# A change to a kernel

A Trainium2 kernel in Tile. Each change is traced through the code before it is run; then its result is given, and at the end why.

## The inputs

From the reference program:

~~~python
D_MODEL = 1024
BATCH = 1
SEQ = 512
DEPTH = 1
N_ATTN_HEADS = 8
HEAD_DIM = 64
ATTN_WIDTH = N_ATTN_HEADS * HEAD_DIM
N_CONV_GROUPS = 8
CONV_GROUP_DIM = 64
CONV_WIDTH = N_CONV_GROUPS * CONV_GROUP_DIM
CONV_KSIZE = 3
D_FF = 2816
Q_BLOCK = 128
N_SUBLAYERS = 3
N_MOD = 3
EPS = 1e-6
FFN_RES_WEIGHT = 0.5
MIX_IN_WIDTH = 3 * CONV_WIDTH + 3 * ATTN_WIDTH + 2 * D_MODEL
CHUNK = 64
PLE_DIM = 256
GMLP_GROUPS = 8
GMLP_GROUP_DIM = 128
GMLP_WIDTH = GMLP_GROUPS * GMLP_GROUP_DIM
GMLP_BLOCK = 128
FOX_HEADS = 16
FOX_HEAD_DIM = 64
FOX_WIDTH = FOX_HEADS * FOX_HEAD_DIM
CONV_WIDTH_2 = 3
N_BRANCH = 2
IN_COLS = 2 * GMLP_WIDTH + 3 * FOX_WIDTH + FOX_HEADS + N_BRANCH * D_MODEL
_drawn_inputs = setup_inputs
def setup_inputs(seed=0):
    out = dict(first_inputs(seed))
    for name, value in second_inputs(seed + 1).items():
        if name != "x":
            out[name + "_2"] = value
    return out
def setup_inputs(seed=0):
    import zlib
    import numpy as np
    out = dict(_drawn_inputs(seed))
    spreads = {}
    factors = {'norm1_g': 8.0,
     'norm2_g': 6.278,
     'b_merge': 8.0,
     'norm3_g': 45.82,
     'norm_mix_g_2': 4.313,
     'gmlp_ln_g_2': 8.0,
     'gmlp_ln_b_2': 8.0,
     'norm_ffn_g_2': 12.215,
     'conv_b_2': 12.459,
     'norm_ple_g_2': 200.0,
     'norm_final_g_2': 22.534,
     'gmlp_b_s_2': 3.014,
     'p_2': 8.0,
     'w_ple_2': 8.0,
     'w_ple_gate_2': 8.0}
    for name, (base, spread) in spreads.items():
        noise = np.random.default_rng([zlib.crc32(name.encode()), seed]).standard_normal(out[name].shape)
        drawn = base * np.exp(spread * noise) if base else spread * noise
        out[name] = __import__('jax').numpy.asarray(drawn.astype(out[name].dtype))
    for name, factor in factors.items():
        out[name] = (out[name] * factor).astype(out[name].dtype)
    return out
~~~

## The kernel

This version passes the check below. Parts that the changes do not touch are left out, as marked.

~~~python
from contextlib import ExitStack, nullcontext
import concourse.bass as bass
import concourse.tile as tile
from concourse import mybir
from concourse.masks import make_identity
from concourse._compat import with_exitstack
F32 = mybir.dt.float32
F32R = mybir.dt.float32r
AF = mybir.ActivationFunctionType
ALU = mybir.AluOpType
P = 128
D = 1024
S = 512
KT = D // P
NB = S // P
FF = 2816
NF = FF // P
EPS = 1e-6
NEG = -1e30
@with_exitstack
def kernel_body(
    ctx: ExitStack, tc: tile.TileContext,
# ... lines 23 to 27 left out
):
    nc = tc.nc
    PSUM = bass.MemoryType.PSUM
    const = ctx.enter_context(tc.tile_pool(name="const", bufs=1))
    wp = ctx.enter_context(tc.tile_pool(name="wp", bufs=2))
    hp = ctx.enter_context(tc.tile_pool(name="hp", bufs=1))
    up = ctx.enter_context(tc.tile_pool(name="up", bufs=KT))
    sp = ctx.enter_context(tc.tile_pool(name="sp", bufs=2))
    ps = ctx.enter_context(tc.tile_pool(name="ps", bufs=4, space=PSUM))
    dr = ctx.enter_context(tc.tile_pool(name="dr", bufs=1, space=bass.MemoryType.DRAM))
    def mm_bank(shape=(P, S)):
        return ps.tile(list(shape), F32, tag="mm", name="mm_ps", bufs=3)
    def z_bank(shape=(P, S)):
        return ps.tile(list(shape), F32, tag="z", name="z_ps")
    def o_bank():
        return ps.tile([P, S], F32, tag="po", name="po_ps", bufs=1)
    ident = const.tile([P, P], F32, name="ident")
    make_identity(nc, ident)
    ones_col = const.tile([P, 1], F32, name="ones_col")
    nc.gpsimd.memset(ones_col, 1.0)
    mhalf = const.tile([P, NB], F32, name="mhalf")
    nc.gpsimd.memset(mhalf, -0.5)
    cols_a = const.tile([P, 88], F32, name="cols_a")
    cols_b = const.tile([P, 120], F32, name="cols_b")
    cols_c = const.tile([P, 132], F32, name="cols_c")
    modc = const.tile([P, 72], F32, name="modc")
    gmod_t = const.tile([P, 3, KT], F32, name="gmod")
    gate_t = const.tile([P, 3, KT], F32, name="gate")
    csil = const.tile([P, KT], F32, name="csil")
    gcomb = const.tile([P, KT], F32, name="gcomb")
    sel = const.tile([P, 1], F32, name="sel_col")
# ... lines 59 to 61 left out
    def set_tables(name):
        tc.keep_in_program_order(nc.scalar.preload_act_table_set(name))
    def row(ap, n):
        return ap.rearrange("(r f) -> r f", f=P)[0:n]
    with tc.tile_pool(name="stage", bufs=1) as stage:
        st_a = stage.tile([88, P], F32, name="st_a")
        st_b = stage.tile([120, P], F32, name="st_b")
        st_c = stage.tile([66, 2, P], F32, name="st_c")
        xs = stage.tile([P, NB, D], F32, name="xs")
        junk = stage.tile([P, D], F32, name="junk")
        ssx = stage.tile([P, NB], F32, name="ssx")
# ... lines 73 to 79 left out
        def raw_tile():
            return wp.tile([P, 8 * 256], F32, tag="raw", name="w_raw")
        def load_w(src, kt, n):
            raw = raw_tile()
            v = raw[:, 0:kt * n].rearrange("p (k n) -> p k n", n=n)
            nc.sync.dma_start(out=v, in_=src.rearrange("(k p) n -> p k n", p=P))
            return raw
        def load_pair(src_a, src_b, kt, n):
            raw = raw_tile()
            v = raw[:, 0:kt * 2 * n].rearrange("p (k two n) -> p k two n", two=2, n=n)
            nc.sync.dma_start(out=v[:, :, 0, :], in_=src_a.rearrange("(k p) n -> p k n", p=P))
            nc.sync.dma_start(out=v[:, :, 1, :], in_=src_b.rearrange("(k p) n -> p k n", p=P))
            return raw
        def load_stack(src_a, src_b, n):
            raw = raw_tile()
            v = raw.rearrange("p (k n) -> p k n", n=n)
            kt = src_a.shape[0] // P
            nc.sync.dma_start(out=v[:, 0:kt, :], in_=src_a.rearrange("(k p) n -> p k n", p=P))
            nc.sync.dma_start(out=v[:, kt:2 * kt, :],
                              in_=src_b.rearrange("(k p) n -> p k n", p=P))
            return raw
        def split_w(src, hi=None, lo=None):
            if hi is None:
                shape = [P, src.shape[1], src.shape[2]]
                hi, lo = (
                    wp.tile([P, 8 * P], F32R, tag=tag, name=tag, bufs=4)[
                        :, 0:shape[1] * shape[2]].rearrange("p (k n) -> p k n", n=shape[2])
                    for tag in ("whi", "wlo"))
            nc.scalar.activation(out=hi, in_=src, func=AF.Copy)
            nc.vector.tensor_tensor(out=lo, in0=src, in1=hi.bitcast(F32), op=ALU.subtract)
            return hi, lo
        def by_feature(raw, kt=KT):
            v = raw[:, 0:kt * 256].rearrange("p (k n) -> p k n", n=256)
            return [split_w(v[:, :, r * P:(r + 1) * P]) for r in range(2)]
        def by_row(raw, kt, n):
            v = raw[:, 0:kt * n].rearrange("p (k n) -> p k n", n=n)
            step = 8 * P // n
            out = []
            for k0 in range(0, kt, step):
                hi, lo = split_w(v[:, k0:k0 + step, :])
                out += [(hi[:, k, :], lo[:, k, :]) for k in range(step)]
            return out
        def proj(acc, w, u, k0=0, cols=slice(0, S)):
            whi, wlo = w
            n = len(u)
            for k in range(n):
                uhi, ulo = u[k]
                a = whi[:, k0 + k, :]
                b = wlo[:, k0 + k, :]
                nc.tensor.matmul(acc, lhsT=a, rhs=uhi[:, cols], start=k == 0, stop=False)
                nc.tensor.matmul(acc, lhsT=a, rhs=ulo[:, cols], start=False, stop=False)
                nc.tensor.matmul(acc, lhsT=b, rhs=uhi[:, cols], start=False, stop=k == n - 1)
        def proj_tok(acc, w, u, t0, c0, n):
            kt = len(u)
            for k in range(kt):
                uhi, ulo = u[k]
                a = uhi[:, t0:t0 + P]
                b = ulo[:, t0:t0 + P]
                wh = w[k][0][:, c0:c0 + n]
                wl = w[k][1][:, c0:c0 + n]
                nc.tensor.matmul(acc, lhsT=a, rhs=wh, start=k == 0, stop=False)
                nc.tensor.matmul(acc, lhsT=a, rhs=wl, start=False, stop=False)
                nc.tensor.matmul(acc, lhsT=b, rhs=wh, start=False, stop=k == kt - 1)
        def split_act(src, pool, tag, bufs=None):
            kw = {} if bufs is None else {"bufs": bufs}
            hi = pool.tile([P, S], F32R, tag=tag + "h", name=tag + "_hi", **kw)
            lo = pool.tile([P, S], F32R, tag=tag + "l", name=tag + "_lo", **kw)
            nc.scalar.activation(out=hi, in_=src, func=AF.Copy)
            nc.vector.tensor_tensor(out=lo, in0=src, in1=hi.bitcast(F32), op=ALU.subtract)
            return hi, lo
        ada_acc = [None]
        def ada_chunk(g, pool):
            q = g % 4
            v = pool.tile([P, KT, 256], F32, tag="adaw", name="ada_w")
            nc.sync.dma_start(out=v, in_=w_ada[0][:, 256 * g:256 * (g + 1)].rearrange(
                "(k p) n -> p k n", p=P))
            if q == 0:
                ada_acc[0] = pool.tile([P, 4, 256], F32, tag="ada", name="ada_acc", bufs=1)
# ... lines 158 to 171 left out
            rows = pool.tile([P, 256], F32, tag="arow", name="ada_rows", bufs=1)
# ... lines 173 to 195 left out
        def shift(sub, j):
            f = (sub * 3) * KT + j
            return modc[:, f:f + 1]
        def gmod(sub, j):
            return gmod_t[:, sub, j:j + 1]
        def gate(sub, j):
            return gate_t[:, sub, j:j + 1]
        h = [hp.tile([P, S], F32, name=f"h{j}") for j in range(KT)]
        ALL = slice(0, S)
        HALVES = (slice(0, S // 2), slice(S // 2, S))
        last_pow = [None]
        def inv_of(ss):
            n = ss.shape[1]
            v = sp.tile([P, NB], F32, tag="var", name="var")[:, 0:n]
            nc.vector.tensor_scalar(out=v, in0=ss, scalar1=1.0 / D, scalar2=EPS, op0=ALU.mult,
                                    op1=ALU.add)
            inv = sp.tile([P, NB], F32, tag="inv", name="inv", bufs=4)[:, 0:n]
            last_pow[0] = nc.gpsimd.tensor_tensor(out=inv, in0=v, in1=mhalf[:, 0:n], op=ALU.pow)
            return inv
        def bcast(inv, bank):
            pb = bank()
            for m in range(inv.shape[1]):
                nc.tensor.matmul(pb[:, m * P:(m + 1) * P],
                                 lhsT=inv[:, m:m + 1].to_broadcast([P, P]), rhs=ident,
                                 start=True, stop=True)
            return pb
        class Stat:
            def __init__(self):
                self.acc = sp.tile([P, S], F32, tag="acc", name="acc", bufs=2)
            def add(self, j, cols=ALL, scale=1.0):
                if j == 0:
                    nc.scalar.activation(out=self.acc[:, cols], in_=h[j][:, cols], func=AF.Square,
                                         scale=scale)
                    return
                sq = sp.tile([P, S], F32, tag="wk", name="sq")
                nc.scalar.activation(out=sq[:, cols], in_=h[j][:, cols], func=AF.Square,
                                     scale=scale)
                nc.vector.tensor_add(out=self.acc[:, cols], in0=self.acc[:, cols],
                                     in1=sq[:, cols])
            def total(self, cols=ALL):
                pv = z_bank()
                m0 = cols.start // P
                n = cols.stop // P - m0
                for m in range(n):
                    self.last = nc.tensor.matmul(
                        pv[:, m:m + 1], lhsT=self.acc[:, (m0 + m) * P:(m0 + m + 1) * P],
                        rhs=ones_col, start=True, stop=True)
                return pv[:, 0:n]
        def new_u():
            return [tuple(up.tile([P, S], F32R, tag=tag, name=tag) for tag in ("uh", "ul"))
                    for _ in range(KT)]
        def modulate(sub, u, pb, cols=ALL):
            for j in range(KT):
                hi, lo = (t[:, cols] for t in u[j])
                t = sp.tile([P, S], F32, tag="wk", name="ut")[:, cols]
                nc.vector.scalar_tensor_tensor(out=t, in0=h[j][:, cols], scalar=gmod(sub, j),
                                               in1=pb[:, 0:cols.stop - cols.start],
                                               op0=ALU.mult, op1=ALU.mult)
                nc.scalar.activation(out=hi, in_=t, func=AF.Identity, bias=shift(sub, j))
                nc.vector.scalar_tensor_tensor(out=lo, in0=t, scalar=shift(sub, j),
                                               in1=hi.bitcast(F32), op0=ALU.add,
                                               op1=ALU.subtract)
        def behind(nxt, j, cols):
            if nxt is None or j < KT - 1 or cols.start == 0:
                return nullcontext()
            return tc.issue_after(nxt.st.last.ins)
        class Modulated:
            def __init__(self, sub):
                self.sub = sub
                self.st = Stat()
                self.pieces = []
            def add(self, j, cols):
                self.st.add(j, cols)
                if j == KT - 1:
                    pb = bcast(inv_of(self.st.total(cols)), z_bank if self.pieces else o_bank)
                    self.pieces.append((pb, cols))
            def operand(self):
                u = new_u()
                for pb, cols in self.pieces:
                    modulate(self.sub, u, pb, cols)
                return u
        def down_tiles(src, kt, by_halves=True):
            pieces = {}
            steps = [(j, ALL) for j in range(KT)]
            if by_halves:
                steps = steps[:6] + [(j, cols) for cols in HALVES for j in range(6, KT)]
            for j, cols in steps:
                q = j // 2
                if q not in pieces:
                    pieces[q] = by_feature(load_w(src[:, 256 * q:256 * (q + 1)], kt, 256), kt)
                yield j, cols, pieces[q][j % 2]
        def scaled(j, g, u=None, cols=ALL):
            if u is None:
                u = tuple(up.tile([P, S], F32R, tag=tag, name=tag) for tag in ("uh", "ul"))
            hi, lo = (t[:, cols] for t in u)
            nc.scalar.activation(out=hi, in_=h[j][:, cols], func=AF.Copy, scale=g[:, j:j + 1])
            nc.vector.scalar_tensor_tensor(out=lo, in0=h[j][:, cols], scalar=g[:, j:j + 1],
                                           in1=hi.bitcast(F32), op0=ALU.mult, op1=ALU.subtract)
            return u
        ple_d = dr.tile([P, NB, D], F32, name="ple_d")
        pin = stage.tile([P, NB, 256], F32, name="pin")
        nc.sync.dma_start(out=pin, in_=p_2[0, 0].rearrange("(m p) e -> p m e", p=P))
        pT = []
# ... lines 299 to 305 left out
        ple = stage.tile([P, NB, D], F32, name="ple")
        def embed(m):
            for hf in range(2):
                pe = mm_bank()
                proj_tok(pe, w, pT, m * P, hf * S, S)
                nc.scalar.activation(out=ple[:, m, hf * S:(hf + 1) * S], in_=pe, func=AF.Copy)
# ... lines 312 to 333 left out
        for half in range(2):
# ... lines 335 to 338 left out
            for kind in range(2):
                c0 = kind * D + 512 * half
                pr = z_bank()
                for kk in range(2):
                    wa = stage.tile([P, 4, 512], F32, tag="wa", name="wa", bufs=4)
# ... lines 344 to 352 left out
                rows = stage.tile([P, 512], F32, tag="rows", name="rows", bufs=2)
# ... lines 354 to 383 left out
    def ffn_first(u, w_gu, w_down, sub, on_final, nxt=None, side=None, early=(), halved=False):
        with tc.tile_pool(name=f"ffn{sub}", bufs=2) as fp:
            for pi, (f0, f1) in enumerate(parts):
                ms = []
                for f in range(f0, f1):
# ... lines 389 to 394 left out
                    hi = fp.tile([P, S], F32R, tag="mh", name="m_hi", bufs=14)
                    lo = fp.tile([P, S], F32R, tag="ml", name="m_lo", bufs=14)
                    for cols in HALVES if halved and f == 0 else (ALL,):
# ... lines 398 to 402 left out
                        sg = fp.tile([P, S], F32, tag="sg", name="sg")[:, 0:n]
                        nc.scalar.activation(out=sg, in_=pg, func=AF.Silu)
                        m = fp.tile([P, S], F32, tag="m", name="m")[:, 0:n]
# ... lines 406 to 424 left out
    def side_ada(f, fp):
        for _ in range(2 if f < 6 else 1):
            if ada_left:
                ada_chunk(ada_left.pop(0), fp)
# ... lines 429 to 433 left out
    CW = 512
    with ExitStack() as mx:
        mp = mx.enter_context(tc.tile_pool(name="mix", bufs=2))
        kp = mx.enter_context(tc.tile_pool(name="mixk", bufs=1))
        negtri = kp.tile([P, P], F32R, name="negtri")
        negones = kp.tile([P, P], F32R, name="negones")
        mask_lt = kp.tile([P, P], F32, name="mask_lt")
        neg_ge = kp.tile([P, P], F32, name="neg_ge")
        tmp = kp.tile([P, P], F32, name="tmpc")
        with tc.issue_after(last_pow[0].ins):
# ... lines 444 to 454 left out
            zero = kp.tile([P, P], F32, name="zero")
            nc.gpsimd.memset(zero, 0.0)
            s_last = [tuple(kp.tile([P, 2 * P], F32R, name=f"s_last{hd}{part}")
# ... lines 458 to 461 left out
        ob = [None] * 4
        cv = [None] * 4
        with tc.tile_pool(name="conv", bufs=2) as cp, tc.tile_pool(name="att", bufs=2) as ap:
            vt = ap.tile([P, NB, CW], F32, name="vt", bufs=1)
# ... lines 466 to 473 left out
            cuts = {}
            def project(jp):
                raw = load_pair(wm[:, 1536 + jp * P:1536 + (jp + 1) * P],
                                wm[:, 2048 + jp * P:2048 + (jp + 1) * P], KT, P)
                wq, wk = by_feature(raw)
                pq = mm_bank()
                proj(pq, wq, u)
                pk = mm_bank()
                proj(pk, wk, u)
                cuts[jp] = stack_qk(nc, ap, pq, pk, 0.125, 4)
            def attend(jp):
# ... lines 485 to 487 left out
                for i in range(NB - 1, -1, -1):
                    for hd in range(2):
                        W = S - i * P
# ... lines 491 to 498 left out
                        e = ap.tile([P, S], F32, tag="e", name="e", bufs=3)[:, 0:W]
# ... lines 500 to 507 left out
                        else:
                            s_hi = ap.tile([P, W], F32R, tag=f"sh{i}{hd}", name="s_hi", bufs=1)
                            s_lo = ap.tile([P, W], F32R, tag=f"sl{i}{hd}", name="s_lo", bufs=1)
# ... lines 511 to 522 left out
                        a = ap.tile([P, W], F32, tag=f"a{i}{hd}", name="a_t", bufs=1)
# ... lines 524 to 526 left out
                for i in range(NB):
                    for hd in range(2):
                        c0 = jp * P + hd * 64
                        nc.tensor.matmul(po[64 * hd:64 * hd + 64, i * P:S],
                                         lhsT=vt[:, i, c0:c0 + 64], rhs=at[i][hd],
                                         start=i == 0, stop=i == NB - 1, skip_group_check=True)
                ob[jp] = mp.tile([P, S], F32, tag="o", name="o", bufs=4)
                nc.vector.tensor_copy(out=ob[jp], in_=po)
            taps = {}
            def conv_step(n):
# ... lines 537 to 539 left out
                for r in range(2):
# ... lines 541 to 543 left out
                    if seg == 0:
                        cc = cp.tile([P, S], F32, tag="cc", name="cc")
                        nc.scalar.activation(out=cc, in_=pc, func=AF.Copy)
                        taps[r] = cc
                    elif seg == 1:
                        vp = cp.tile([P, S + 2], F32, tag="vp", name="vp")
                        nc.gpsimd.memset(vp[:, 0:2], 0.0)
                        nc.vector.tensor_mul(out=vp[:, 2:S + 2], in0=taps[r], in1=pc)
                        y = mp.tile([P, S], F32, tag="y", name="y", bufs=4)
                        wt = [cols_b[:, 16 + 4 * k + j:17 + 4 * k + j] for k in range(3)]
                        nc.scalar.activation(out=y, in_=vp[:, 0:S], func=AF.Copy, scale=wt[0])
                        for k in (1, 2):
                            nc.vector.scalar_tensor_tensor(out=y, in0=vp[:, k:k + S],
# ... lines 557 to 563 left out
            steps = iter(range(6))
            for jp in range(4):
                if jp < 3:
                    project(jp + 1)
                attend(jp)
                for _ in range((1, 1, 2, 2)[jp]):
                    conv_step(next(steps))
        with tc.tile_pool(name="mrg", bufs=2) as gp:
            cv = [split_act(t, gp, "cv", 4) for t in cv]
            ob = [split_act(t, gp, "o", 4) for t in ob]
            mg = []
            for q in range(4):
# ... lines 576 to 578 left out
                for r in range(2):
# ... lines 580 to 584 left out
                    for br, src in ((0, cv), (1, ob)):
                        pg = mm_bank()
                        proj(pg, w[br], u)
                        sg = gp.tile([P, S], F32, tag="sg", name="sg")
# ... lines 589 to 595 left out
                        else:
                            nc.vector.tensor_add(out=sg, in0=sg, in1=tot)
                            mg.append(split_act(sg, gp, "mg", KT))
            nxt = Modulated(2)
            for j, cols, w in down_tiles(w_out[0], KT):
# ... lines 601 to 608 left out
    O_V, O_Q, O_K, O_F, O_G = 4096, 2048, 3072, 5120, 5136
    wf = const.tile([P, KT, 16], F32, name="wf")
    tc.keep_in_program_order(nc.sync.dma_start(
        out=wf, in_=wi[:, O_F:O_F + 16].rearrange("(k p) n -> p k n", p=P)))
    wfg = const.tile([P, KT, 32], F32, name="wfg")
# ... lines 614 to 617 left out
    sel16 = const.tile([P, 16], F32, name="sel16")
# ... lines 619 to 624 left out
    def end_of_first(j, cols):
        st1.add(j, cols)
        st2.add(j, cols, g_fin[:, j:j + 1])
        if u2[j] is None:
            u2[j] = tuple(up.tile([P, S], F32R, tag=tag, name=tag) for tag in ("uh", "ul"))
        scaled(j, gcomb, u2[j], cols)
    ffn_first(u, ffn2_w_gu[0], ffn2_w_down[0], 2, end_of_first, halved=True)
    u = u2
    def bcast_sb(inv, pool):
        pb = bcast(inv, o_bank)
        t = pool.tile([P, S], F32, tag="invb", name="invb", bufs=1)
        nc.scalar.activation(out=t, in_=pb, func=AF.Copy)
        return t
    set_tables("natural_log_exp_and_others")
    with ExitStack() as mx:
        with ExitStack() as ax:
            mp = mx.enter_context(tc.tile_pool(name="mix2", bufs=1, side="right"))
            m1 = [mp.tile([P, S], F32, name=f"m1_{j}") for j in range(KT)]
            zv0 = mp.tile([P, NB, 256], F32, name="zv0")
            op = ax.enter_context(tc.tile_pool(name="o2", bufs=5))
            ob = []
            with tc.tile_pool(name="att2", bufs=2) as ap:
                kp = ap
                vts = []
                pvs = {}
                def value_weights(q):
                    vts.append(op.tile([P, NB, 256], F32, tag="vo", name="vt"))
                    return by_row(load_w(wi[:, O_V + 256 * q:O_V + 256 * (q + 1)], KT, 256),
                                  KT, 256)
                def value(q, m, w):
                    pvs[m] = mm_bank()
                    proj_tok(pvs[m][:, 0:256], w, u, m * P, 0, 256)
                def value_out(q, m):
                    nc.scalar.activation(out=vts[q][:, m, :], in_=pvs.pop(m)[:, 0:256],
                                         func=AF.Copy, scale=invt[:, m:m + 1])
                w = value_weights(0)
                for m in range(2):
                    value(0, m, w)
                v1 = sp.tile([P, NB], F32, tag="var", name="v1")
                nc.vector.tensor_scalar(out=v1, in0=st1.total(), scalar1=1.0 / D, scalar2=EPS,
                                        op0=ALU.mult, op1=ALU.add)
                vt2 = sp.tile([P, NB], F32, tag="ss2", name="vt2")
# ... lines 667 to 669 left out
                invt = const.tile([P, NB], F32, name="invt")
                nc.gpsimd.tensor_tensor(out=invt, in0=vt2, in1=mhalf, op=ALU.pow)
                inv1 = sp.tile([P, NB], F32, tag="inv", name="inv1", bufs=4)
                nc.gpsimd.tensor_tensor(out=inv1, in0=v1, in1=mhalf, op=ALU.pow)
                pf = z_bank()
                for k in range(KT):
                    g = k % 4
                    nc.tensor.matmul(pf[32 * g:32 * g + 32, :], lhsT=wfg[:, k, :], rhs=h[k],
                                     start=k < 4, stop=k >= 4, skip_group_check=True)
                fg = kp.tile([P, S], F32, tag="q32", name="fg", bufs=1)
                nc.vector.tensor_copy(out=fg, in_=pf)
# ... lines 681 to 686 left out
                for m in range(NB):
                    nc.tensor.matmul(pf[:, 16 * m:16 * m + 16], lhsT=fg[:, m * P:(m + 1) * P],
                                     rhs=sel16, start=True, stop=True)
                value(0, 3, w)
                value_out(0, 3)
                mge = kp.tile([P, 1, P], F32, name="mge", bufs=1)
# ... lines 693 to 696 left out
                triu = kp.tile([P, P], F32, name="triu", bufs=1)
                ones = kp.tile([P, P], F32, name="ones", bufs=1)
                nc.gpsimd.memset(ones, 1.0)
                nc.gpsimd.affine_select(out=triu, in_=ones, pattern=[[1, P]],
                                        compare_op=ALU.is_ge, fill=0.0, base=0,
                                        channel_multiplier=-1)
                bfb = kp.tile([P, 16], F32, name="bfb", bufs=1)
                nc.gpsimd.dma_start(out=bfb, in_=b_f_2[0:1, :].to_broadcast([P, 16]))
                fl = kp.tile([P, NB, 16], F32, name="fl", bufs=1)
# ... lines 706 to 709 left out
                lf = kp.tile([P, NB, 16], F32, name="lf", bufs=1)
# ... lines 711 to 713 left out
                nc.vector.scalar_tensor_tensor(out=lf, in0=fl, scalar=0.0, in1=lf, op0=ALU.min,
                                               op1=ALU.subtract)
                pb = bcast(inv1, o_bank)
                for j in range(KT):
                    nc.vector.scalar_tensor_tensor(out=h[j], in0=h[j], scalar=g_fin[:, j:j + 1],
                                                   in1=pb, op0=ALU.mult, op1=ALU.mult)
                def values(q):
                    w = value_weights(q)
                    for m in range(NB):
                        value(q, m, w)
                        value_out(q, m)
                values(1)
                pcum = z_bank()
                for m in range(NB):
                    for b in range(m + 1):
                        nc.tensor.matmul(pcum[:, 16 * m:16 * m + 16],
                                         lhsT=triu if b == m else ones, rhs=lf[:, b, :],
                                         start=b == 0, stop=b == m)
                cum = kp.tile([P, NB, 16], F32, name="cum", bufs=1)
# ... lines 733 to 737 left out
                cumt = kp.tile([16, S], F32, name="cumt", bufs=1)
                nc.vector.tensor_copy(out=cumt, in_=pct[0:16, :])
                cum_d = dr.tile([16, S], F32, name="cum_d")
                nc.gpsimd.dma_start(out=cum_d, in_=cumt)
                values(3)
                parts_of = {}
                outs = {}
                def project(jp):
                    raw = load_pair(wi[:, O_Q + jp * P:O_Q + (jp + 1) * P],
                                    wi[:, O_K + jp * P:O_K + (jp + 1) * P], KT, P)
                    wq, wk = by_feature(raw)
                    pq = mm_bank()
                    proj(pq, wq, u)
                    q32 = ap.tile([P, S], F32, tag="q32", name="q32", bufs=1)
                    nc.vector.tensor_mul(out=q32, in0=pq, in1=invb)
                    pk = mm_bank()
                    proj(pk, wk, u)
                    k32 = ap.tile([P, S], F32, tag="k32", name="k32", bufs=1)
                    nc.vector.tensor_mul(out=k32, in0=pk, in1=invb)
                    parts_of[jp] = stack_qk(nc, ap, q32, k32, -0.125, 4)
                def scores(head):
                    qs, k1, k2 = (t[head % 2] for t in parts_of[head // 2])
                    cb = ap.tile([P, S], F32, tag="cb", name="cb")
                    nc.gpsimd.dma_start(out=cb, in_=cum_d[head:head + 1, :].to_broadcast([P, S]))
                    cm = ap.tile([P, NB, P], F32, tag="cm", name="cm")
                    nc.gpsimd.tensor_add(out=cm, in0=cb.rearrange("p (n s) -> p n s", s=P),
                                         in1=mge.to_broadcast([P, NB, P]))
                    probs = []
                    low = ap.tile([P, NB], F32, tag="low", name="low")
                    off = ap.tile([P, NB], F32, tag="off", name="off")
                    sms = ap.tile([P, NB], F32, tag="sms", name="sms")
                    for i in range(NB):
                        W = (i + 1) * P
                        N = max(W, 256)
                        z = z_bank()
                        nc.tensor.matmul(z[:, 0:N], lhsT=qs[:, i * P:W], rhs=k1[:, 0:N],
                                         start=True, stop=False)
                        nc.tensor.matmul(z[:, 0:N], lhsT=qs[:, i * P:W], rhs=k2[:, 0:N],
                                         start=False, stop=True)
                        sc = ap.tile([P, W], F32, tag=f"sc{i}", name="sc")
                        if i:
                            nc.vector.tensor_tensor_reduce(
                                out=sc[:, 0:W - P], in0=z[:, 0:W - P], in1=cb[:, 0:W - P],
                                scale=1.0, scalar=3e38, op0=ALU.add, op1=ALU.min,
                                accum_out=off[:, i:i + 1])
                        nc.vector.tensor_tensor_reduce(
                            out=sc[:, W - P:W], in0=z[:, W - P:W], in1=cm[:, i, :],
                            scale=1.0, scalar=off[:, i:i + 1] if i else 3e38, op0=ALU.add,
                            op1=ALU.min, accum_out=low[:, i:i + 1])
                        probs.append(sc)
                    peak = ap.tile([P, NB], F32, tag="peak", name="peak")
                    nc.vector.tensor_sub(out=peak, in0=cum[:, :, head], in1=low)
                    nc.vector.tensor_sub(out=peak, in0=cum[:, :, head], in1=peak)
                    for i in range(NB):
                        nc.scalar.activation(out=probs[i], in_=probs[i], func=AF.Exp,
                                             scale=-1.0, bias=peak[:, i:i + 1],
                                             accum_out=sms[:, i:i + 1])
                    return probs, sms
                def weigh(head, probs, sms):
                    jp, hd = divmod(head, 2)
                    c0 = 64 * (head % 4)
                    nc.vector.reciprocal(out=sms, in_=sms)
                    for i in range(NB):
# ... lines 801 to 803 left out
                    if hd == 0:
                        outs[jp] = o_bank()
                    po = outs[jp]
                    for b in range(NB):
                        px = z_bank()
                        W = S - b * P
                        for i in range(b, NB):
                            nc.tensor.transpose(px[:, (i - b) * P:(i - b + 1) * P],
                                                probs[i][:, b * P:(b + 1) * P], ident)
                        pT = ap.tile([P, W], F32, tag=f"pT{b}", name="pT", bufs=1)
                        if b % 2 == 0:
                            nc.scalar.activation(out=pT, in_=px[:, 0:W], func=AF.Copy)
                        else:
                            nc.vector.tensor_copy(out=pT, in_=px[:, 0:W])
                        nc.tensor.matmul(po[64 * hd:64 * hd + 64, b * P:S],
                                         lhsT=vts[head // 4][:, b, c0:c0 + 64], rhs=pT,
                                         start=b == 0, stop=b == NB - 1, skip_group_check=True)
                    if hd == 0:
                        return
                    if jp % 2 == 0:
                        outs["o"] = op.tile([P, 2, S], F32, tag="vo", name="o")
                    nc.vector.tensor_copy(out=outs["o"][:, jp % 2, :], in_=po)
                    ob.append(outs["o"][:, jp % 2, :])
                project(0)
                ready = None
                for head in range(16):
                    now = scores(head)
                    if ready is not None:
                        weigh(head - 1, *ready)
                    ready = now
                    if head % 2 == 0 and head < 14:
                        project(head // 2 + 1)
                def gate_b(j):
                    if j % 2 == 0:
                        gw[0] = by_feature(load_w(wi[:, O_G + D + P * j:O_G + D + P * (j + 2)],
                                                  KT, 256))
                    pg = mm_bank()
                    proj(pg, gw[0][j % 2], u)
                    nc.vector.tensor_mul(out=m1[j], in0=pg, in1=invb)
# ... lines 843 to 847 left out
            vp = vx.enter_context(tc.tile_pool(name="gv2", bufs=2, side="right"))
            wsr = vp.tile([P, 8, P], F32, tag="big", bufs=1, name="wsr")
            nc.gpsimd.dma_start(out=wsr, in_=gmlp_w_s_2[0].rearrange("g t s -> t g s"))
            wsT = vp.tile([P, 8, P], F32, name="wsT", bufs=1)
            for half in range(2):
                px = z_bank((P, 4, P))
                for g in range(4):
                    nc.tensor.transpose(px[:, g, :], wsr[:, 4 * half + g, :], ident)
                nc.vector.tensor_copy(out=wsT[:, 4 * half:4 * half + 4, :], in_=px)
            nc.gpsimd.memset(wsT[64:128, :, 0:64], 0.0)
            lng = vp.tile([P, D], F32, tag="big", bufs=1, name="lng")
            nc.gpsimd.dma_start(out=lng, in_=gmlp_ln_g_2[0:1, :].to_broadcast([P, D]))
            zv = vp.tile([P, NB, D], F32, name="zv", bufs=1)
            for q in range(4):
                raw = load_w(wi[:, D + 256 * q:D + 256 * (q + 1)], KT, 256)
                w = by_row(raw, KT, 256)
                for m in range(NB):
                    pv = mm_bank()
                    proj_tok(pv[:, 0:256], w, u, m * P, 0, 256)
                    nc.scalar.activation(out=zv[:, m, 256 * q:256 * (q + 1)] if q else zv0[:, m],
                                         in_=pv[:, 0:256], func=AF.Copy,
                                         scale=invt[:, m:m + 1])
            mv = vp.tile([P, NB, 2], F32, name="mv", bufs=1)
            var = vp.tile([P, NB], F32, name="lvar", bufs=1)
            rstd = vp.tile([P, NB], F32, name="rstd", bufs=1)
            for m in range(NB):
# ... lines 874 to 877 left out
                bs = vp.tile([P, 2, 6], F32, tag="bs", name="bs")
# ... lines 879 to 885 left out
                nc.vector.tensor_scalar(out=zv[:, m, :], in0=zv[:, m, :],
                                        scalar1=mv[:, m, 0:1], scalar2=rstd[:, m:m + 1],
                                        op0=ALU.subtract, op1=ALU.mult)
                nc.gpsimd.tensor_mul(out=zv[:, m, :], in0=zv[:, m, :], in1=lng)
            lnb = vp.tile([P, D], F32, tag="big", bufs=1, name="lnb")
# ... lines 891 to 893 left out
            with tc.tile_pool(name="mb2", bufs=2) as gp:
                ob = [split_act(t, gp, "o", 8) for t in ob]
                for q in range(4):
                    wb = by_feature(load_w(w_branch_b_2[0][:, 256 * q:256 * (q + 1)], KT,
                                             256))
                    for r in range(2):
                        j = 2 * q + r
                        nc.scalar.activation(out=m1[j], in_=m1[j], func=AF.Sigmoid)
                        py = mm_bank()
                        proj(py, wb[r], ob)
                        nc.vector.tensor_mul(out=m1[j], in0=m1[j], in1=py)
        with ExitStack() as gx:
            agp = gx.enter_context(tc.tile_pool(name="ga2", bufs=8))
            av = []
            with tc.tile_pool(name="gm2", bufs=2) as gp:
                bsb = gp.tile([P, 8, P], F32, name="bsb", bufs=1)
# ... lines 910 to 912 left out
                for q in range(4):
                    w = by_feature(load_w(wi[:, 256 * q:256 * (q + 1)], KT, 256))
                    for r in range(2):
# ... lines 916 to 918 left out
                        zu = gp.tile([P, S], F32, tag="zu", name="zu")
# ... lines 920 to 922 left out
                        for n in range(NB):
                            nc.tensor.matmul(pm[:, n, :], lhsT=zv[:, n, g * P:(g + 1) * P],
                                             rhs=wsT[:, g, :], start=True, stop=True)
                        mixed = gp.tile([P, NB, P], F32, tag="mixed", name="mixed")
                        nc.vector.tensor_add(out=mixed, in0=pm,
                                             in1=bsb[:, g:g + 1, :].to_broadcast([P, NB, P]))
                        nc.vector.tensor_mul(out=zu, in0=zu,
                                             in1=mixed.rearrange("p n t -> p (n t)"))
                        av.append(split_act(zu, agp, "a"))
            vx.close()
            mgp = gx.enter_context(tc.tile_pool(name="mg2", bufs=8))
            with tc.tile_pool(name="ma2", bufs=2) as gp:
                mg = []
                for q in range(4):
# ... lines 937 to 940 left out
                    for r in range(2):
# ... lines 942 to 944 left out
                        sg = gp.tile([P, S], F32, tag="sg", name="sg")
# ... lines 946 to 950 left out
                        nc.vector.tensor_add(out=sg, in0=sg, in1=m1[j])
                        mg.append(split_act(sg, mgp, "mg"))
                st = Stat()
                un = []
                for q in range(4):
                    w = by_feature(load_w(w_out_2[0][:, 256 * q:256 * (q + 1)], KT, 256))
                    for r in range(2):
# ... lines 958 to 961 left out
                        st.add(j)
                        un.append(scaled(j, g_ffn))
    u = un
    invb = bcast_sb(inv_of(st.total()), sp)
    st = Stat()
    un = [None] * KT
    def end_of_ffn(j, cols):
        st.add(j, cols)
        un[j] = scaled(j, g_ple, un[j], cols)
    with tc.tile_pool(name="ffnb", bufs=2) as fp:
        wu = w_up_2[0]
        for pi, (f0, f1) in enumerate(parts):
            ms = []
            for f in range(f0, f1):
# ... lines 976 to 979 left out
                for br in range(2):
                    pu = mm_bank()
                    proj(pu, w[br], u)
                    xp = fp.tile([P, S + 2], F32, tag="xp", name="xp")
# ... lines 984 to 986 left out
                    y = fp.tile([P, S], F32, tag=f"y{br}", name="y")
# ... lines 988 to 1008 left out
    with tc.tile_pool(name="fin", bufs=2) as fp:
        pl = fp.tile([P, NB, D], F32, name="pl", bufs=1)
        nc.gpsimd.dma_start(out=pl, in_=ple_d)
        gfb = fp.tile([P, D], F32, name="gfb", bufs=1)
        nc.gpsimd.dma_start(
            out=gfb, in_=norm_final_g_2.rearrange("(o n) -> o n", o=1).to_broadcast([P, D]))
        xt = fp.tile([P, NB, D], F32, name="xt", bufs=1)
        ss = fp.tile([P, NB, 4], F32, name="ss", bufs=1)
        sums = fp.tile([P, NB], F32, name="sums", bufs=1)
        for q in range(4):
            cs = slice(256 * q, 256 * (q + 1))
            w = by_row(load_w(w_ple_gate_2[0][:, cs], KT, 256), KT, 256)
            for m in range(NB):
# ... lines 1022 to 1031 left out
                sg = fp.tile([P, 256], F32, tag="sg", name="sg", bufs=4)
# ... lines 1033 to 1035 left out
                sq = fp.tile([P, 256], F32, tag="sq", name="sq")
# ... lines 1037 to 1047 left out
                iv = fp.tile([P, 1], F32, tag="iv", name="iv")
# ... lines 1049 to 1060 left out
def stack_qk(nc, pool, q, k, scale, bufs=4):
    qs, k1, k2 = [], [], []
    for hd in range(2):
        own = slice(64 * hd, 64 * hd + 64)
        oth = slice(64 - 64 * hd, 128 - 64 * hd)
        a = pool.tile([P, S], F32R, tag="qs", name="qs", bufs=bufs)
        nc.scalar.activation(out=a[own], in_=q[own], func=AF.Copy, scale=scale)
        nc.vector.scalar_tensor_tensor(out=a[oth], in0=q[own], scalar=scale,
                                       in1=a[own].bitcast(F32), op0=ALU.mult, op1=ALU.subtract)
        b = pool.tile([P, S], F32R, tag="k1", name="k1", bufs=bufs)
        d = pool.tile([P, S], F32R, tag="k2", name="k2", bufs=bufs)
        nc.scalar.activation(out=b[own], in_=k[own], func=AF.Copy)
        nc.scalar.activation(out=b[oth], in_=b[own].bitcast(F32), func=AF.Copy)
        nc.vector.tensor_tensor(out=d[own], in0=k[own], in1=b[own].bitcast(F32),
                                op=ALU.subtract)
        nc.vector.tensor_copy(out=d[oth], in_=d[own].bitcast(F32))
        qs.append(a)
        k1.append(b)
        k2.append(d)
    return qs, k1, k2
_INS = ['x', 'c', 'w_ada', 'b_ada', 'norm1_g', 'ffn1_w_gu', 'ffn1_w_down', 'norm2_g', 'w_mix_in',
# ... lines 1082 to 1086 left out
_OUTS = [((1, 512, 1024), 'float32')]
def kernel(**inputs):
# ... lines 1089 to 1095 left out
    for name in _INS:
        a = _np.ascontiguousarray(inputs[name])
        arrays[f"in_{name}_dram"] = a
        args.append(nc.dram_tensor(f"in_{name}_dram", a.shape, _mybir.dt.from_np(a.dtype), kind="ExternalInput").ap())
    for i, (shape, dtype) in enumerate(_OUTS):
        dt = _mybir.dt.from_np(_np.dtype(dtype))
        args.append(nc.dram_tensor(f"out_{i}_dram", shape, dt, kind="ExternalOutput").ap())
# ... lines 1103 to 1108 left out
~~~

## The check

Each version is built for the chip and then run in the instruction-level simulator with its race detector on. The run must end, and the outputs must be finite and agree with the reference within bounds. A version can fail by a data race, a semaphore race, a deadlock, NaN or inf, wrong values, a read of memory that it has not written, or a refusal by the build. The simulator fills memory that was never written with NaN and refuses most reads of bytes that still belong to an earlier tile. Tile gives a tile its slot at its first write; tiles of one tag take their slots in the order in which the code first writes them, while other ready work may be reordered; a deadlock over slots is found when the kernel is built.

## Change 1, to the kernel above

~~~diff
--- before.py
+++ after.py
@@ -695,7 +695,7 @@
                                         pattern=[[-1, P]], compare_op=ALU.is_ge, fill=-NEG,
                                         base=0, channel_multiplier=1)
                 triu = kp.tile([P, P], F32, name="triu", bufs=1)
-                ones = kp.tile([P, P], F32, name="ones", bufs=1)
+                ones = kp.tile([P, P], F32, tag="ones", name="ones", bufs=1)
                 nc.gpsimd.memset(ones, 1.0)
                 nc.gpsimd.affine_select(out=triu, in_=ones, pattern=[[1, P]],
                                         compare_op=ALU.is_ge, fill=0.0, base=0,
@@ -735,13 +735,26 @@
                 pct = z_bank()
                 for m in range(NB):
                     nc.tensor.transpose(pct[0:16, m * P:(m + 1) * P], cum[:, m, :], ident)
-                cumt = kp.tile([16, S], F32, name="cumt", bufs=1)
+                cumt = kp.tile([16, S], F32, tag="k32", name="cumt", bufs=1)
                 nc.vector.tensor_copy(out=cumt, in_=pct[0:16, :])
                 cum_d = dr.tile([16, S], F32, name="cum_d")
                 nc.gpsimd.dma_start(out=cum_d, in_=cumt)
                 values(3)
                 parts_of = {}
                 outs = {}
+                zero = kp.tile([P, P], F32, tag="ones", name="zero2", bufs=1)
+                nc.gpsimd.memset(zero, 0.0)
+                vsplit = [kp.tile([P, NB, 192], F32R, name=f"vsplit{hd}", bufs=1)
+                          for hd in range(2)]
+                last_p = [kp.tile([P, 2 * P], F32R, name=f"last_p{part}", bufs=1)
+                          for part in range(2)]
+                for hd in range(2):
+                    z0 = 128 * (1 - hd)
+                    for b in range(NB):
+                        nc.vector.tensor_copy(out=vsplit[hd][:, b, z0:z0 + 64],
+                                              in_=zero[:, 0:64])
+                for t in last_p:
+                    nc.vector.tensor_copy(out=t[:, 0:P], in_=zero)
                 def project(jp):
                     raw = load_pair(wi[:, O_Q + jp * P:O_Q + (jp + 1) * P],
                                     wi[:, O_K + jp * P:O_K + (jp + 1) * P], KT, P)
@@ -754,12 +767,12 @@
                     proj(pk, wk, u)
                     k32 = ap.tile([P, S], F32, tag="k32", name="k32", bufs=1)
                     nc.vector.tensor_mul(out=k32, in0=pk, in1=invb)
-                    parts_of[jp] = stack_qk(nc, ap, q32, k32, -0.125, 4)
+                    parts_of[jp] = stack_qk(nc, ap, q32, k32, -0.125, 3)
                 def scores(head):
                     qs, k1, k2 = (t[head % 2] for t in parts_of[head // 2])
                     cb = ap.tile([P, S], F32, tag="cb", name="cb")
                     nc.gpsimd.dma_start(out=cb, in_=cum_d[head:head + 1, :].to_broadcast([P, S]))
-                    cm = ap.tile([P, NB, P], F32, tag="cm", name="cm")
+                    cm = ap.tile([P, NB, P], F32, tag="cm", name="cm", bufs=1)
                     nc.gpsimd.tensor_add(out=cm, in0=cb.rearrange("p (n s) -> p n s", s=P),
                                          in1=mge.to_broadcast([P, NB, P]))
                     probs = []
@@ -801,29 +814,46 @@
                         nc.vector.tensor_scalar(out=probs[i], in0=probs[i],
                                                 scalar1=sms[:, i:i + 1], scalar2=None,
                                                 op0=ALU.mult)
-                    if hd == 0:
-                        outs[jp] = o_bank()
-                    po = outs[jp]
+                    own = slice(64 * hd, 64 * hd + 64)
+                    main = slice(64 - 64 * hd, 128 - 64 * hd)
+                    vs = vsplit[hd]
+                    v = vts[head // 4][:, :, c0:c0 + 64]
+                    lo0 = 128 * hd
+                    nc.scalar.activation(out=vs[:, :, 64:128], in_=v, func=AF.Copy)
+                    nc.vector.tensor_tensor(out=vs[:, :, lo0:lo0 + 64], in0=v,
+                                            in1=vs[:, :, 64:128].bitcast(F32), op=ALU.subtract)
+                    both = slice(64 * hd, 64 * hd + P)
+                    single = slice(64 - 64 * hd, 64 - 64 * hd + P)
+                    po = o_bank()
                     for b in range(NB):
                         px = z_bank()
                         W = S - b * P
                         for i in range(b, NB):
                             nc.tensor.transpose(px[:, (i - b) * P:(i - b + 1) * P],
                                                 probs[i][:, b * P:(b + 1) * P], ident)
-                        pT = ap.tile([P, W], F32, tag=f"pT{b}", name="pT", bufs=1)
-                        if b % 2 == 0:
-                            nc.scalar.activation(out=pT, in_=px[:, 0:W], func=AF.Copy)
+                        if b < NB - 1:
+                            ph, pl = (ap.tile([P, W], F32R, tag=f"p{part}", name="pT") for part in "hl")
+                            pad = 0
                         else:
-                            nc.vector.tensor_copy(out=pT, in_=px[:, 0:W])
-                        nc.tensor.matmul(po[64 * hd:64 * hd + 64, b * P:S],
-                                         lhsT=vts[head // 4][:, b, c0:c0 + 64], rhs=pT,
-                                         start=b == 0, stop=b == NB - 1, skip_group_check=True)
-                    if hd == 0:
-                        return
-                    if jp % 2 == 0:
+                            ph, pl = last_p
+                            pad = P
+                        nc.scalar.activation(out=ph[:, pad:pad + W], in_=px[:, 0:W],
+                                             func=AF.Copy)
+                        nc.vector.tensor_tensor(out=pl[:, pad:pad + W], in0=px[:, 0:W],
+                                                in1=ph[:, pad:pad + W].bitcast(F32),
+                                                op=ALU.subtract)
+                        q0 = b * P - pad
+                        nc.tensor.matmul(po[:, q0:S], lhsT=vs[:, b, both], rhs=ph,
+                                         start=b == 0, stop=False)
+                        nc.tensor.matmul(po[:, q0:S], lhsT=vs[:, b, single], rhs=pl,
+                                         start=False, stop=b == NB - 1)
+                    if head % 4 == 0:
                         outs["o"] = op.tile([P, 2, S], F32, tag="vo", name="o")
-                    nc.vector.tensor_copy(out=outs["o"][:, jp % 2, :], in_=po)
-                    ob.append(outs["o"][:, jp % 2, :])
+                    o = outs["o"][:, jp % 2, :]
+                    nc.scalar.activation(out=o[own], in_=po[main], func=AF.Copy)
+                    nc.vector.tensor_add(out=o[own], in0=o[own], in1=po[own])
+                    if hd:
+                        ob.append(o)
                 project(0)
                 ready = None
                 for head in range(16):
~~~

### Trace

1. Hunks in order.
 - `ones` gets an explicit tag "ones".
 - `cumt` [16, S] moves to tag "k32" (one slot, 2048 B).
 - New: `zero` under tag "ones"; `vsplit0/1` [P, 4, 192] F32R; `last_p0/1` [P, 256] F32R; zero fills of parts of them.
 - `stack_qk` bufs go from 4 to 3 (tags qs, k1, k2); `cm` bufs from 2 to 1.
 - `weigh`: V is split into hi/lo in `vsplit[hd]`, P into `ph`/`pl` (tags "ph", "pl", two slots) or `last_p`. `po` is a fresh bank per head over all 128 partitions, with two matmuls per block and no `skip_group_check`. `o` is allocated at `head % 4 == 0`, and the two halves of `po` are added into `o[own]`.

2. Shared one-slot tags: can a second tile wait on a reader that comes later? `ones` is last read as `lhsT=triu if b == m else ones` in the `pcum` loop. The memset of `zero` comes after that in code, so only finished work is waited on. `cumt` is read only by `dma_start(out=cum_d, in_=cumt)`. The first `k32` is written in `project(0)`, later again. It writes all 128 partitions, so the 16-partition predecessor leaves nothing behind.

3. Three slots for qs, two tiles per project.
 - `project(0)`: hd0 in slot 0, hd1 in slot 1.
 - After `scores(0)`, `project(1)`: hd0 takes slot 2; hd1 needs slot 0, whose last reader is `scores(0)`, already issued.
 - `scores(1)` reads slot 1. `scores(2)` reads slot 2.
 - `project(2)` then takes slots 1 and 2, freed by `scores(1)` and `scores(2)`.
 - The last, `project(7)`, follows `scores(12)` and needs the tiles of heads 11 and 12, both already read.
 No cycle; k1 and k2 follow the same count. `cm` of head h is read only by the reduces of `scores(h)`, ahead of the next gpsimd add.

4. Column layout of `vsplit`.
 - hd 0: z0 = 128, so zeros at 128:192; hi at 64:128; lo0 = 0, so lo at 0:64. `both` = 0:128 is lo|hi; `single` = 64:192 is hi|zero. Rows 0:64 of `po` get lo·ph + hi·pl and rows 64:128 get hi·ph.
 - hd 1: zeros at 0:64, lo at 128:192. `both` = 64:192 is hi|lo; `single` = 0:128 is zero|hi. Rows 0:64 get hi·ph; rows 64:128 get lo·ph + hi·pl.
 With own = 0:64 or 64:128 and main the other half, `o[own]` = hi·ph + lo·ph + hi·pl in both cases. The dropped lo·lo product is what `proj` drops too, so a value fault does not arise from it. Every column of the 192 has a writer before the first matmul.

5. Blocks. b = 0: W = 512, pad = 0, `po[:, 0:512]`, start=True. b = 1: W = 384, `po[:, 128:512]`. b = 2: W = 256. b = 3: W = 128, pad = 128, q0 = 384 - 128 = 256, rhs is the full 256 columns of `last_p`. Are its first 128 zero? `for t in last_p: nc.vector.tensor_copy(out=t[:, 0:P], in_=zero)` writes them, and only `pad:pad + W` = 128:256 is rewritten afterwards. Columns 256:384 therefore gain zero. Shapes agree everywhere.

6. Accumulation. The Trainium skill's PSUM page says that a `first_mm` matmul clears bits for its bank and quadrants and then sets the bits of its outputs. The b = 0 matmul covers 512 columns and 128 partitions, so all later writes with start=False add. No other group uses that bank while `po` lives: tag "po" has one slot, and transposes go to z banks. The stop lands only on 256:512; `last_mm` has no hardware effect according to that page. Whether the simulator's group check, no longer skipped, objects to a narrower stop is not shown by printed lines; the group is a single one in its bank now, unlike the halves that `attend` interleaves.

7. `po` reuse. Head h+1 asks for the one slot after the activation and the add of head h have been issued. The two readers are ordered through `o[own]`, so ACT and DVE do not read the bank together. For `px`, `pl` needs `ph`, which orders ACT before DVE on the same bank.

8. `vo` slots: four `vts` plus one free. `o` of head 0 takes the fifth. At head 4 the next needs `vts[0]`, read last by the activation and subtraction of `weigh(3)`, which precede. At head 8, `vts[1]`; at head 12, `vts[2]`. `jp % 2` is 0 for heads 0-1 and 1 for heads 2-3, and `if hd:` appends once per jp, in order.

9. Operand rules. `tensor_add` has `o[own]` in SBUF and `po[own]` in PSUM: one PSUM tensor input, which the PSUM page allows. The activation moves 64 partitions from `po[main]` to `o[own]`; both start at 0 or 64, as in `stack_qk`. Matmul operands are F32R on both sides, written by ACT or DVE as F32R. GpSimd touches only SBUF `zero`. `vs` takes both subtraction inputs from partition 0. Reuse of `vsplit[hd]` two heads later waits on tracked matmuls.

10. Space per partition.
 - Added: vsplit 2×3072 = 6144, last_p 2048, ph/pl 8192, together 16384.
 - Removed: pT 2048+1536+1024+512 = 5120, cumt 2048, qs/k1/k2 6144, cm 2048, together 15360.
 Net +1024 B. Visible outer pools: const about 4160, hp 16384, up 32768, wp 49152, sp 8448, op 20480, mix2 20480, together 151872. Visible att2: 57920; `invb` 2048. Total 211840 against 208 KiB = 212992, the usable size that the SBUF page gives approximately. 1152 B remain, less whatever the omitted lines allocate, so this fits on what is printed but narrowly.

11. Names. `zero` is rebound only after the first mixer has finished with it. `outs` now keeps just "o"; no printed line reads `outs[jp]` any longer.

12. Weighing: no certain fault. The riskiest new access is the full-width read of `last_p`, closed by the zero copies of step 5; the remaining doubts are the tight space and the unskipped group check. Forecast: the version should pass.

Verdict before the run: it passes the check (chance of passing: 80 in 100).

### Result

The version passed the check. It also gave the right result on a Trainium2 chip.

## Why change 1 passed

A near version was refused by the build:

~~~text
ValueError: Not enough space for pool "att2" with 70.0625 kb per partition, max_allocated=0 in MemoryType.SB. There was 57.53125 kb per partition left
  Pool allocated at kernel.py:646
  line 1135, in kernel: kernel_body(tc, *args)
~~~

From that version to this one (the hunks that bear on the fault; one other is left out):

~~~diff
--- before.py
+++ after.py
@@ -696,5 +696,5 @@
                                         base=0, channel_multiplier=1)
                 triu = kp.tile([P, P], F32, name="triu", bufs=1)
-                ones = kp.tile([P, P], F32, name="ones", bufs=1)
+                ones = kp.tile([P, P], F32, tag="ones", name="ones", bufs=1)
                 nc.gpsimd.memset(ones, 1.0)
                 nc.gpsimd.affine_select(out=triu, in_=ones, pattern=[[1, P]],
@@ -736,5 +736,5 @@
                 for m in range(NB):
                     nc.tensor.transpose(pct[0:16, m * P:(m + 1) * P], cum[:, m, :], ident)
-                cumt = kp.tile([16, S], F32, name="cumt", bufs=1)
+                cumt = kp.tile([16, S], F32, tag="k32", name="cumt", bufs=1)
                 nc.vector.tensor_copy(out=cumt, in_=pct[0:16, :])
                 cum_d = dr.tile([16, S], F32, name="cum_d")
@@ -743,10 +743,10 @@
                 parts_of = {}
                 outs = {}
-                zero = kp.tile([P, P], F32, name="zero2", bufs=1)
+                zero = kp.tile([P, P], F32, tag="ones", name="zero2", bufs=1)
                 nc.gpsimd.memset(zero, 0.0)
                 vsplit = [kp.tile([P, NB, 192], F32R, name=f"vsplit{hd}", bufs=1)
                           for hd in range(2)]
-                last_p = [[kp.tile([P, 2 * P], F32R, name=f"last_p{hd}{part}", bufs=1)
-                           for part in range(2)] for hd in range(2)]
+                last_p = [kp.tile([P, 2 * P], F32R, name=f"last_p{part}", bufs=1)
+                          for part in range(2)]
                 for hd in range(2):
                     z0 = 128 * (1 - hd)
@@ -768,10 +768,10 @@
                     k32 = ap.tile([P, S], F32, tag="k32", name="k32", bufs=1)
                     nc.vector.tensor_mul(out=k32, in0=pk, in1=invb)
-                    parts_of[jp] = stack_qk(nc, ap, q32, k32, -0.125, 4)
+                    parts_of[jp] = stack_qk(nc, ap, q32, k32, -0.125, 3)
                 def scores(head):
                     qs, k1, k2 = (t[head % 2] for t in parts_of[head // 2])
                     cb = ap.tile([P, S], F32, tag="cb", name="cb")
                     nc.gpsimd.dma_start(out=cb, in_=cum_d[head:head + 1, :].to_broadcast([P, S]))
-                    cm = ap.tile([P, NB, P], F32, tag="cm", name="cm")
+                    cm = ap.tile([P, NB, P], F32, tag="cm", name="cm", bufs=1)
                     nc.gpsimd.tensor_add(out=cm, in0=cb.rearrange("p (n s) -> p n s", s=P),
                                          in1=mge.to_broadcast([P, NB, P]))
@@ -833,9 +833,8 @@
                                                 probs[i][:, b * P:(b + 1) * P], ident)
                         if b < NB - 1:
-                            ph, pl = (ap.tile([P, W], F32R, tag=f"p{part}{b}", name="pT",
-                                              bufs=1) for part in "hl")
+                            ph, pl = (ap.tile([P, W], F32R, tag=f"p{part}", name="pT") for part in "hl")
                             pad = 0
                         else:
-                            ph, pl = last_p[hd]
+                            ph, pl = last_p
                             pad = P
                         nc.scalar.activation(out=ph[:, pad:pad + W], in_=px[:, 0:W],
~~~

The easiest place to break was SBUF space. The message says "att2" asked for 70.0625 KiB with 57.53125 KiB left, which is 12.53125 KiB too much.

The lines that differ save 13.5 KiB. `stack_qk(..., 3)` saves 6 KiB. `cumt` under "k32", two `last_p` tiles instead of four, and `cm` with `bufs=1` save 2 KiB each. The two-slot "ph"/"pl" tags save 1 KiB, and `zero` under "ones" saves 0.5 KiB. The pool becomes 56.5625 KiB, leaving 0.96875 KiB.

Apart from `zero`, every one of these savings is needed by this arithmetic; no version with only one undone was run. The deciding rule comes from the message and the tag rule: tiles of one tag share `bufs` slots sized to the largest.

Sharing stays safe because each earlier tile is read before its successor is written. `ones` is last read in the `pcum` loop, `cumt` by the DMA to `cum_d`, and `project(7)` takes the slots of heads 11 and 12 after `scores(12)`. The single `last_p` pair keeps its zero columns because both heads rewrite only `pad:pad + W`.

The trace in hindsight. The forecast was right. Step 10 decided it. Its 57920 B for att2 is exactly 56.5625 KiB, the near version's 70.0625 less 13.5. Its 1152 B margin was counted against the approximate 208 KiB; the message gives 992 B.



The pass settles step 6's doubt that the group check might object to the narrower stop, and step 12's doubt about space. Step 10 depended on left-out lines and said so.

To carry over. When a change adds tiles to a nearly full SBUF pool, add up each tag as slots times its largest tile. For every slot shared to save space, check that the earlier tile's last read comes before the next tile's first write.
